# A change to a kernel

A Trainium2 kernel in Tile. Each change is traced through the code before it is run; then its result is given, and at the end why.

## The inputs

From the reference program:

~~~python
D_MODEL = 1024
BATCH = 1
SEQ = 512
DEPTH = 2
HEAD_DIM = 64
N_HEADS = 4
BRANCH_WIDTH = N_HEADS * HEAD_DIM
N_BRANCHES = 4
Q_BLOCK = 128
RMS_EPS = 1e-6
DSW_PATTERNS = ((128, 1), (512, 4), (2048, 16))
MLA_Q_RANK = 192
MLA_KV_RANK = 128
MLA_NOPE_DIM = 64
MLA_ROPE_DIM = 32
MLA_V_DIM = 64
ROPE_THETA = 10000.0
NSA_CMP_BLOCK = 32
NSA_CMP_STRIDE = 16
NSA_CMP_HIDDEN = 128
NSA_SEL_BLOCK = 64
NSA_TOP_N = 16
NSA_WINDOW = 512
NSA_KV_DIM = 64
NSA_FORCE_SCORE = 1e9
N_ALIBI_HEADS = 8
D_IN = sum(w for _, w in IN_SPLITS)
kernel_name = "hybrid_gated_dilated_mla_nsa_stickbreaking"
_drawn_inputs = setup_inputs
def setup_inputs(seed: int = 0) -> dict:
    key = jax.random.key(seed)
    ks = jax.random.split(key, 18)
    f32 = jnp.float32
    def nrm(k, shape, fan_in):
        return jax.random.normal(k, shape, f32) * (fan_in ** -0.5)
    def gain(k, shape):
        return 1.0 + 0.05 * jax.random.normal(k, shape, f32)
    return {
        "x": jax.random.normal(ks[0], (BATCH, SEQ, D_MODEL), f32),
        "norm_g": gain(ks[1], (DEPTH, D_MODEL)),
        "w_in": nrm(ks[2], (DEPTH, D_MODEL, D_IN), D_MODEL),
        "mla_q_norm": gain(ks[3], (DEPTH, MLA_Q_RANK)),
        "mla_w_uq": nrm(ks[4], (DEPTH, MLA_Q_RANK, N_HEADS * (MLA_NOPE_DIM + MLA_ROPE_DIM)), MLA_Q_RANK),
        "mla_kv_norm": gain(ks[5], (DEPTH, MLA_KV_RANK)),
        "mla_w_ukv": nrm(ks[6], (DEPTH, MLA_KV_RANK, N_HEADS * (MLA_NOPE_DIM + MLA_V_DIM)), MLA_KV_RANK),
        "nsa_pos": 0.1 * jax.random.normal(ks[7], (DEPTH, 2, NSA_CMP_BLOCK, NSA_KV_DIM), f32),
        "nsa_w1": nrm(ks[8], (DEPTH, 2, NSA_CMP_BLOCK * NSA_KV_DIM, NSA_CMP_HIDDEN), NSA_CMP_BLOCK * NSA_KV_DIM),
        "nsa_b1": 0.02 * jax.random.normal(ks[9], (DEPTH, 2, NSA_CMP_HIDDEN), f32),
        "nsa_w2": nrm(ks[10], (DEPTH, 2, NSA_CMP_HIDDEN, NSA_KV_DIM), NSA_CMP_HIDDEN),
        "nsa_b2": 0.02 * jax.random.normal(ks[11], (DEPTH, 2, NSA_KV_DIM), f32),
        "w_branch": nrm(ks[12], (DEPTH, N_BRANCHES, BRANCH_WIDTH, D_MODEL), BRANCH_WIDTH),
        "w_merge": nrm(ks[13], (DEPTH, N_BRANCHES, D_MODEL, D_MODEL), D_MODEL),
        "b_merge": 0.02 * jax.random.normal(ks[14], (DEPTH, N_BRANCHES, D_MODEL), f32),
        "w_out": nrm(ks[15], (DEPTH, D_MODEL, D_MODEL), D_MODEL),
        "final_norm_g": gain(ks[16], (D_MODEL,)),
    }
def setup_inputs(seed=0):
    import zlib
    import numpy as np
    out = dict(_drawn_inputs(seed))
    spreads = {}
    factors = {'mla_q_norm': 8.0,
     'mla_kv_norm': 8.0,
     'nsa_pos': 4.018,
     'nsa_b1': 8.0,
     'nsa_b2': 8.0,
     'b_merge': 8.0}
    for name, (base, spread) in spreads.items():
        noise = np.random.default_rng([zlib.crc32(name.encode()), seed]).standard_normal(out[name].shape)
        drawn = base * np.exp(spread * noise) if base else spread * noise
        out[name] = __import__('jax').numpy.asarray(drawn.astype(out[name].dtype))
    for name, factor in factors.items():
        out[name] = (out[name] * factor).astype(out[name].dtype)
    return out
~~~

## The kernel

This version passes the check below. Parts that the changes do not touch are left out, as marked.

~~~python
import math
from contextlib import ExitStack
import numpy as np
import concourse.bass as bass
import concourse.tile as tile
from concourse import mybir
from concourse._compat import with_exitstack
F32 = mybir.dt.float32
F32R = mybir.dt.float32r
AF = mybir.ActivationFunctionType
OP = mybir.AluOpType
PSUM = bass.MemoryType.PSUM
P = 128
DEPTH, S, D, DIN = 2, 512, 1024, 3564
NT = S // P
KD = D // P
NH, HD = 4, 64
QR, KVR, ROPE = 192, 128, 32
HB = HD + ROPE
# ... lines 20 to 22 left out
SLOPES = [2.0 ** -(i + 1) for i in range(8)]
SLOPES_A, SLOPES_C = SLOPES[0::2], SLOPES[1::2]
COL = {}
# ... lines 26 to 30 left out
    COL[_n] = _o
# ... lines 32 to 35 left out
def shape_constants():
# ... lines 37 to 43 left out
    tab = np.zeros((P, 7, S), f)
    for h in range(NH):
        tab[:, h] = np.where(ok, SLOPES_A[h] * d - logc, BIG)
    tab[:, 4] = np.where(d >= 0, 0.0, BIG)
    tab[:, 5] = np.where(d >= 0, d, BIG)
    tab[:, 6] = np.where(d >= 1, 0.0, -BIG)
    t = np.arange(S).reshape(NT, P).T
# ... lines 51 to 57 left out
    small = np.zeros((P, 128 + 32 + 2), f)
    small[:, :128] = np.eye(P)
    r = np.arange(64)
    small[:64, 128:160] = (r[:, None] % 32 == n[None, :])
    for ch in range(2):
        for h in range(2):
            small[64 * h:64 * h + 64, 160 + ch] = -0.125 / SLOPES_C[2 * ch + h]
    return {"tab": tab, "cmp_tab": cmp_tab, "rope_tab": rope_tab, "small": small}
@with_exitstack
def hybrid_trunk(ctx: ExitStack, tc: tile.TileContext, x, norm_g, w_in, mla_q_norm, mla_w_uq, mla_kv_norm,
                 mla_w_ukv, nsa_pos, nsa_w1, nsa_b1, nsa_w2, nsa_b2, w_branch, w_merge, b_merge, w_out,
                 final_norm_g, tab_d, cmp_tab_d, rope_tab_d, small_d, out):
    nc = tc.nc
    V, A, G, T = nc.vector, nc.scalar, nc.gpsimd, nc.tensor
    const = ctx.enter_context(tc.tile_pool(name="const", bufs=1))
    wp = ctx.enter_context(tc.tile_pool(name="wp", bufs=1))
    sb = ctx.enter_context(tc.tile_pool(name="sb", bufs=1))
    ps = ctx.enter_context(tc.tile_pool(name="ps", bufs=1, space=PSUM))
    dram = ctx.enter_context(tc.tile_pool(name="dram", bufs=1, space=bass.MemoryType.DRAM))
    n_names = [0]
    def mk(pool, shape, dt, tag, bufs):
# ... lines 79 to 85 stand in the diff
        return mk(sb, [P, S], F32, "su", 4)
# ... lines 87 to 93 stand in the diff
        return mk(sb, shape, F32, tag, bufs)
    def ps_d():
        return mk(ps, [P, 512], F32, "pd", 3)
    def ps_s():
        return mk(ps, [P, 512], F32, "pss", 2)
    def ps_t():
        return mk(ps, [P, 512], F32, "pt", 2)
    def ps_o():
        return mk(ps, [P, 512], F32, "po", 1)
    small = const.tile([P, 162], F32, name="small")
    nc.sync.dma_start(small, small_d)
# ... lines 105 to 116 stand in the diff
    x_mid = dram.tile([S, D], F32, name="x_mid")
    hT = [const.tile([P, KD, S], F32R, name=f"hT{i}") for i in range(2)]
    def split(hi, lo, src, scale=None, engine=A):
        if scale is None:
            if engine is A:
                A.activation(hi, src, AF.Copy)
            else:
                engine.tensor_copy(hi, src)
            V.tensor_tensor(lo, src, hi.bitcast(F32), op=OP.subtract)
        else:
            A.activation(hi, src, AF.Copy, scale=scale)
            V.scalar_tensor_tensor(lo, src, scale, hi.bitcast(F32), op0=OP.mult, op1=OP.subtract)
    def mm3(acc, sh, sl, mh, ml, start, stop):
        T.matmul(acc, sh, mh, start=start, stop=False)
        T.matmul(acc, sh, ml, start=False, stop=False)
        T.matmul(acc, sl, mh, start=False, stop=stop)
    def bcast_rows(ap, n):
        return bass.AP(tensor=ap.tensor, offset=ap.offset, ap=[[0, P], [1, n]])
    def row_rstd(sq, n, width=1):
        v = tiny([P, width])
        G.tensor_scalar(v, sq, 1.0 / n, EPS, op0=OP.mult, op1=OP.add)
        r = tiny([P, width])
        G.tensor_tensor(r, v, half_neg.to_broadcast([P, width]), op=OP.pow)
        return r
    half_neg = const.tile([P, 1], F32, name="half_neg")
    G.memset(half_neg, -0.5)
    def norm_tile(xt, g_b):
        sq = tiny([P, 3])
        xn = s4([P, D])
        for i in range(2):
            A.activation(xn[:, 512 * i:512 * i + 512], xt[i], AF.Square, accum_out=sq[:, i:i + 1])
        G.tensor_tensor(sq[:, 2:3], sq[:, 0:1], sq[:, 1:2], op=OP.add)
        r = row_rstd(sq[:, 2:3], D)
        for i in range(2):
            V.scalar_tensor_tensor(xn[:, 512 * i:512 * i + 512], xt[i], r, g_b[:, 512 * i:512 * i + 512],
                                   op0=OP.mult, op1=OP.mult)
        return xn
    def to_hT(xn, t):
        for b in range(2):
            pt = ps_t().rearrange("p (a q) -> p a q", a=4)
            for j in range(4):
                c = 4 * b + j
                T.transpose(pt[:, j, :], xn[:, c * P:(c + 1) * P], ident)
            split(hT[0][:, 4 * b:4 * b + 4, t * P:(t + 1) * P], hT[1][:, 4 * b:4 * b + 4, t * P:(t + 1) * P], pt)
    def wview(w, r0, rows, c0, cols):
        return w[r0:r0 + rows, c0:c0 + cols].rearrange("(k p) c -> p k c", p=P)
    class Group:
        def __init__(self, parts, nk):
            self.nk = nk
            self.st = stage([P, nk, 256])
            for k0, k1, c0, c1, ap in parts:
                nc.sync.dma_start(self.st[:, k0:k1, c0:c1], ap)
        def chunk(self, j):
            hi, lo = w5([P, self.nk, P], F32R), w5([P, self.nk, P], F32R)
            split(hi, lo, self.st[:, :, j * P:(j + 1) * P])
            return hi, lo
    def in_group(l, c0):
        return Group([(0, KD, 0, 256, wview(w_in[l], 0, D, c0, 256))], KD)
    def proj_T(w, acc):
# ... lines 176 to 189 stand in the diff
    def proj_nat(ws, src, t, acc):
        for k in range(KD):
            hi, lo = ws[k // 2]
            tok = slice(t * P, (t + 1) * P)
            mm3(acc, src[0](k)[:, tok], src[1](k)[:, tok], hi[:, k % 2], lo[:, k % 2], k == 0, k == KD - 1)
    h_src = (lambda k: hT[0][:, k], lambda k: hT[1][:, k])
    def qk_unit(q, k, base, rows, qt, width):
        s = ps_s()
        r = slice(base, base + rows)
        tok = slice(qt * P, (qt + 1) * P)
        mm3(s[:, :width], q[0][r, tok], q[1][r, tok], k[0][r, :width], k[1][r, :width], True, True)
        return s
    def softmax_unit(s, table, scale, width, gate=None):
        e = unit_tile()
        st = tiny([P, 3], "stat", 12)
        V.tensor_tensor_reduce(e[:, :width], s[:, :width], table, op0=OP.add, op1=OP.min, scale=scale,
                               scalar=3e38, accum_out=st[:, 0:1])
        A.activation(e[:, :width], e[:, :width], AF.Exp, scale=-1.0, bias=st[:, 0:1], accum_out=st[:, 1:2])
        V.reciprocal(st[:, 2:3], st[:, 1:2])
        if gate is None:
            G.tensor_scalar(e[:, :width], e[:, :width], st[:, 2:3], 1.0, op0=OP.mult, op1=OP.mult)
        else:
            G.tensor_scalar(e[:, :width], e[:, :width], st[:, 2:3], gate, op0=OP.mult, op1=OP.mult)
        return e
    def pv_unit(e, qt, v, acc, half, started, last):
        pt = ps_t().rearrange("p (a q) -> p a q", a=4)
        for kb in range(qt + 1):
            T.transpose(pt[:, kb], e[:, kb * P:(kb + 1) * P], ident)
        pT = pt_tile()
        A.activation(pT[:, :qt + 1], pt[:, :qt + 1], AF.Copy)
        o = acc[64 * half:64 * half + 64, qt * P:(qt + 1) * P]
# ... lines 221 to 233 stand in the diff
        A.activation(y[0][:, c], t, AF.Copy)
        G.tensor_tensor(y[1][:, c], t, y[0][:, c].bitcast(F32), op=OP.subtract)
    def rope_nat(dst1, dst2, x1, x2, shape, cos, sin):
        a, b = tiny(shape, "rope", 4), tiny(shape, "rope", 4)
        G.tensor_tensor(a, x1, cos, op=OP.mult)
        G.tensor_tensor(b, x2, sin, op=OP.mult)
        c, d = tiny(shape, "rope", 4), tiny(shape, "rope", 4)
        G.tensor_tensor(c, x1, sin, op=OP.mult)
# ... lines 242 to 247 stand in the diff
        return g_b
    g_b = None
    for t in range(NT):
        xt = s4([P, D])
        A.dma_start(xt, x_rows[t * P:(t + 1) * P])
        if g_b is None:
            g_b = load_gain(norm_g[0])
        xn = norm_tile((xt[:, :512], xt[:, 512:]), g_b)
        to_hT(xn, t)
    for l in range(DEPTH):
# ... lines 258 to 265 stand in the diff
        cv = sb.tile([P, NT, 140], F32, tag="cv", name=f"cv{l}", bufs=1)
        kpe = sb.tile([P, NT, ROPE], F32, tag="kpe", name=f"kpe{l}", bufs=1)
        for t in range(NT):
            acc = ps_d()
            proj_nat(nb_w, h_src, t, acc[:, :NB_W])
            n_ = s2([P, KPE0])
            A.activation(n_, acc[:, :KPE0], AF.Copy)
# ... lines 273 to 311 stand in the diff
            A.activation(j_[:, :QR], nb[t][:, :QR], AF.Square, scale=(KVR / QR) ** 0.5, accum_out=sq[:, 0:1])
            A.activation(j_[:, QR:], nb[t][:, QR:], AF.Square, accum_out=sq[:, 1:2])
            r = row_rstd(sq, KVR, 2)
            V.scalar_tensor_tensor(nb[t][:, :QR], nb[t][:, :QR], r[:, 0:1], gain[:, :QR], op0=OP.mult, op1=OP.mult)
            V.scalar_tensor_tensor(nb[t][:, QR:], nb[t][:, QR:], r[:, 1:2], gain[:, QR:], op0=OP.mult, op1=OP.mult)
        cq = [s4([HB, 2, S], F32R) for _ in range(2)]
        ckv = s4([P, 2, S], F32R)
        for th in range(2):
            pt = ps_t().rearrange("p (k a q) -> p k a q", k=2, a=2)
            for a in range(2):
                for k in range(2):
                    T.transpose(pt[:HB, k, a], nb[2 * th + a][:, k * HB:(k + 1) * HB], ident)
            tk = slice(2 * th * P, (2 * th + 2) * P)
            split(cq[0][:, :, tk], cq[1][:, :, tk], pt[:HB].rearrange("p k a q -> p k (a q)"))
        pt = ps_t()
# ... lines 327 to 332 stand in the diff
        split(uq[0], uq[1], st[:HB, :, :NH * HB])
        st = stage([P, 512])
        nc.sync.dma_start(st, mla_w_ukv[l])
        ukv = s4([P, 2, 512], F32R)
        split(ukv[:, 0], ukv[:, 1], st)
        cos = rope_tab[:, 0, :, None, :].to_broadcast([P, NT, 2, ROPE // 2])
        sin = rope_tab[:, 1, :, None, :].to_broadcast([P, NT, 2, ROPE // 2])
        kpe_r = sb.tile([P, NT, ROPE], F32, tag="kpe_r", name=f"kpe_r{l}", bufs=1)
        rope_nat(kpe_r[:, :, :16], kpe_r[:, :, 16:], kpe[:, :, :16], kpe[:, :, 16:], [P, NT, 16],
                 rope_tab[:, 0], rope_tab[:, 1])
        qn = [s4([P, NT, 2, HB]) for _ in range(2)]
        kn = [s4([P, NT, 2, HB]) for _ in range(2)]
        v_b = s4([P, NT, 256])
        for t in range(NT):
            tok = slice(t * P, (t + 1) * P)
            acc = ps_d()
            for k in range(2):
                mm3(acc[:, :NH * HB], cq[0][:, k, tok], cq[1][:, k, tok], uq[0][:, k], uq[1][:, k], k == 0, k == 1)
            a4 = acc[:, :NH * HB].rearrange("p (h c) -> p h c", h=NH)
            for pr in range(2):
                A.activation(qn[pr][:, t], a4[:, 2 * pr:2 * pr + 2], AF.Copy)
            acc = ps_d()
            mm3(acc, ckv[:, 0, tok], ckv[:, 1, tok], ukv[:, 0], ukv[:, 1], True, True)
            a4 = acc.rearrange("p (h c) -> p h c", h=NH)
            for pr in range(2):
                V.tensor_copy(kn[pr][:, t, :, :HD], a4[:, 2 * pr:2 * pr + 2, :HD])
            V.tensor_copy(v_b[:, t].rearrange("p (h c) -> p h c", h=NH), a4[:, :, HD:])
        for pr in range(2):
# ... lines 361 to 458 stand in the diff
        acc = ps_d()
        proj_T(grp.chunk(0), acc)
        bt = []
        for s_ in range(2):
            sm = s2([P, 16, 32])
            tokv = acc[64 * s_:64 * s_ + 64].rearrange("p (n q r) -> p r q n", r=2, q=8)
# ... lines 465 to 471 stand in the diff
            V.memset(b_[:, :, 31:64:32].bitcast(F32), 0.0)
            split(b_[:, :, :NCMP], b_[:, :, 32:32 + NCMP], sm[:, :, :NCMP])
            bt.append(b_)
        acc = ps_d()
        proj_T(grp.chunk(1), acc)
        ks, kw = s4([P, 2, S], F32R), s4([P, 2, S], F32R)
        for j, o in ((0, ks), (1, kw)):
            src = acc[64 * j:64 * j + 64]
            for hf in range(2):
                r = slice(64 * hf, 64 * hf + 64)
                split(o[r, 0], o[r, 1], src)
        hid = tiny([P, 2, 32], "hid", 1)
        for s_ in range(2):
            st = stage([P, 16, P])
            nc.sync.dma_start(st, nsa_w1[l, s_].rearrange("(q p) c -> p q c", p=P))
            acc = ps_d()
            for q4 in range(4):
                w_ = s4([P, 4, 2, P], F32R)
                split(w_[:, :, 0], w_[:, :, 1], st[:, 4 * q4:4 * q4 + 4])
                for q in range(4):
                    T.matmul(acc[:64, :256], bt[s_][:, 4 * q4 + q], w_[:, q].rearrange("p a c -> p (a c)"),
                             start=(4 * q4 + q == 0), stop=(4 * q4 + q == 15))
            gs = s2([P, 256])
            A.activation(gs[:64], acc[:64, :256], AF.Copy)
            pt = ps_t()
            T.matmul(pt[:, :32], gs[:64, :P], sel, start=True, stop=False)
            T.matmul(pt[:, :32], gs[:32, P:], ident[:32, :32], start=False, stop=True)
            V.tensor_scalar(hid[:, s_], pt[:, :32], b1[:, s_:s_ + 1], None, op0=OP.add)
        c0 = math.sqrt(2.0 / math.pi)
        u = tiny([P, 64], "gelu", 2)
        hf_ = hid.rearrange("p s n -> p (s n)")
        V.tensor_tensor(u, hf_, hf_, op=OP.mult)
        V.tensor_scalar(u, u, 0.044715, 1.0, op0=OP.mult, op1=OP.add)
        V.tensor_tensor(u, u, hf_, op=OP.mult)
        A.activation(u, u, AF.Tanh, scale=c0)
        V.tensor_scalar(u, u, 0.5, 0.5, op0=OP.mult, op1=OP.add)
        V.tensor_tensor(hf_, u, hf_, op=OP.mult)
        pt = ps_t()
        T.matmul(pt[:, :32], w2k.rearrange("p a d -> p (a d)"), hid[:, 0], start=True, stop=True)
        kc = tiny([P, 2, 32], "kc", 1)
        kcr = sb.tile([P, 2, 32], F32R, tag="kcr", name=f"kcr{l}", bufs=1)
        V.tensor_scalar(kc[:, 0], pt[:, :32], b2k, None, op0=OP.add)
        split(kcr[:, 0], kcr[:, 1], kc[:, 0], engine=V)
        hv4 = tiny([P, NH, 32], "hv4", 1)
        V.tensor_copy(hv4, hid[:, 1][:, None, :].to_broadcast([P, NH, 32]))
        pt = ps_t()
        T.matmul(pt[:, :64], hv4.rearrange("p h n -> p (h n)"), w2v, start=True, stop=True)
        vbd = tiny([P, 2, P], "vbd", 1)
        V.memset(vbd, 0.0)
        for h in range(NH):
            V.tensor_tensor(vbd[32 * h:32 * h + 32, h // 2, 64 * (h % 2):64 * (h % 2) + 64],
                            pt[32 * h:32 * h + 32, :64], b2v[32 * h:32 * h + 32], op=OP.add)
        cg = tiny([P, NT, 12], "cg", 1)
# ... lines 525 to 532 stand in the diff
            for t in range(NT):
                tok = slice(t * P, (t + 1) * P)
                q = c_q[h // 2]
                mm3(sc_[h % 2][:, h // 2, t], q[0][r, tok], q[1][r, tok], kcr[r, 0], kcr[r, 1], True, True)
        ec = unit_tile()
        ecv = ec.rearrange("p (h t n) -> p h t n", h=NH, n=32)
        for h in range(NH):
            V.tensor_tensor(ecv[:, h], sc_[h % 2][:, h // 2], cmp_tab, op=OP.add)
        m16 = tiny([P, NH * NT], "m16", 3)
        e16 = ec.rearrange("p (u n) -> p u n", n=32)
        V.tensor_reduce(m16, e16, axis=mybir.AxisListType.X, op=OP.min)
        V.tensor_scalar(m16, m16, 1e29, None, op0=OP.min)
        V.tensor_tensor(e16, e16, m16[:, :, None].to_broadcast([P, NH * NT, 32]), op=OP.subtract)
        for h in range(NH):
            A.activation(ecv[:, h], ecv[:, h], AF.Exp, scale=-SLOPES_C[h])
        s16 = tiny([P, NH * NT], "m16", 3)
        V.tensor_reduce(s16, e16, axis=mybir.AxisListType.X, op=OP.add)
        V.tensor_scalar(s16, s16, 1e-30, None, op0=OP.max)
        r16 = tiny([P, NH * NT], "m16", 3)
        V.reciprocal(r16, s16)
        V.tensor_tensor(r16.rearrange("p (h t) -> p t h", h=NH), r16.rearrange("p (h t) -> p t h", h=NH),
                        cgv[:, :, :, 0], op=OP.mult)
        pc = s2([P, NT, NH, 32])
        for h in range(NH):
            V.tensor_tensor(pc[:, :, h], ecv[:, h],
                            r16[:, h * NT:(h + 1) * NT, None].to_broadcast([P, NT, 32]), op=OP.mult)
        pt = ps_t()
        for t in range(NT):
            T.transpose(pt[:, t * P:(t + 1) * P], pc[:, t].rearrange("p h n -> p (h n)"), ident)
        pcT = s2([P, S])
        A.activation(pcT, pt, AF.Copy)
        y[2] = new_y()
        for pr in range(2):
            acc = ps_o()
            T.matmul(acc, vbd[:, pr], pcT, start=True, stop=False, skip_group_check=True)
            for qt in range(NT):
                w = (qt + 1) * P
                for part, kt, v0 in ((1, ks, 0), (2, kw, 64)):
                    es = []
# ... lines 572 to 609 stand in the diff
            src = (x_rows if l == 0 else x_mid)[t * P:(t + 1) * P]
            xh = [unit_tile(), s2([P, S])]
            for hf in range(2):
                A.dma_start(xh[hf], src[:, 512 * hf:512 * hf + 512])
            xs.append(xh)
# ... lines 615 to 621 stand in the diff
                xh = xs[t][hf]
                V.tensor_tensor(xh, acc, xh, op=OP.add)
                if hf == 1:
                    rows = slice(t * P, (t + 1) * P)
                    if not last:
                        for i in range(2):
                            A.dma_start(x_mid[rows, 512 * i:512 * i + 512], xs[t][i])
                    xn = norm_tile(xs[t], g_b)
                    if last:
                        nc.sync.dma_start(out_rows[rows], xn)
                    else:
                        to_hT(xn, t)
_INS = ["x", "norm_g", "w_in", "mla_q_norm", "mla_w_uq", "mla_kv_norm", "mla_w_ukv", "nsa_pos", "nsa_w1",
        "nsa_b1", "nsa_w2", "nsa_b2", "w_branch", "w_merge", "b_merge", "w_out", "final_norm_g"]
_OUTS = [((1, 512, 1024), "float32")]
def kernel(**inputs):
    import concourse.bacc as _bacc
    from concourse.bass_utils import run_bass_kernel_spmd as _run
    nc = _bacc.Bacc("TRN2", target_bir_lowering=False, num_devices=1)
    arrays, args = {}, []
    named = [(n, np.ascontiguousarray(inputs[n])) for n in _INS] + list(shape_constants().items())
    for name, a in named:
        arrays[f"in_{name}_dram"] = a
        args.append(nc.dram_tensor(f"in_{name}_dram", a.shape, mybir.dt.from_np(a.dtype), kind="ExternalInput").ap())
    for i, (shape, dtype) in enumerate(_OUTS):
        dt = mybir.dt.from_np(np.dtype(dtype))
        args.append(nc.dram_tensor(f"out_{i}_dram", shape, dt, kind="ExternalOutput").ap())
# ... lines 649 to 652 left out
~~~

## The check

Each version is built for the chip and then run in the instruction-level simulator with its race detector on. The run must end, and the outputs must be finite and agree with the reference within bounds. A version can fail by a data race, a semaphore race, a deadlock, NaN or inf, wrong values, a read of memory that it has not written, or a refusal by the build. The simulator fills memory that was never written with NaN and refuses most reads of bytes that still belong to an earlier tile. Tile gives a tile its slot at its first write; tiles of one tag take their slots in the order in which the code first writes them, while other ready work may be reordered; a deadlock over slots is found when the kernel is built. The race detector takes semaphore waits and drains, with what follows from them, as order. Queue order serves between TensorE's matmuls and transposes, except in the row-tile case below; on another engine it does not order a compute instruction's write after an earlier compute instruction's read, whatever the distance. It also counts as data races, when nothing orders them, two engines on one PSUM bank and 32-partition quadrant, reads included; two matmuls from different row tiles of one tiling mode into one bank and quadrant; and two Pool instructions in which different Q7 cores both read or both write the same 16 partitions, the cores being counted from each operand's start partition. A wait on an engine's compute instruction covers its earlier compute instructions. Most reads of SBUF or PSUM bytes last written under another tensor's name are refused, padding included.

## Change 1, to the kernel above

~~~diff
--- before.py
+++ after.py
@@ -79,7 +79,7 @@
         n_names[0] += 1
         return pool.tile(list(shape), dt, tag=tag, name=f"{tag}_{n_names[0]}", bufs=bufs)
     def s4(shape, dt=F32):
-        return mk(sb, shape, dt, "s4", 14)
+        return mk(sb, shape, dt, "s4", 19)
     def s2(shape, dt=F32):
         return mk(sb, shape, dt, "s2", 6)
     def unit_tile():
@@ -87,7 +87,7 @@
     def pt_tile():
         return mk(sb, [P, NT, P], F32, "pt", 3)
     def w5(shape, dt=F32):
-        return mk(wp, shape, dt, "w5", 9)
+        return mk(wp, shape, dt, "w5", 6)
     def stage(shape):
         return mk(wp, shape, F32, "stage", 2)
     def tiny(shape, tag="tiny", bufs=16):
@@ -105,12 +105,12 @@
     ident = small[:, :128]
     sel = small[:64, 128:160]
     cscale = small[:, 160:162]
-    tab = const.tile([P, 7, S], F32, name="tab")
+    tab = const.tile([P, 3, S], F32, name="tab")
     cmp_tab = const.tile([P, NT, 32], F32, name="cmp_tab")
     rope_tab = const.tile([P, 2, NT, ROPE // 2], F32, name="rope_tab")
     def load_tables():
         A.dma_start(rope_tab, rope_tab_d)
-        A.dma_start(tab, tab_d)
+        A.dma_start(tab, tab_d[:, NH:])
         A.dma_start(cmp_tab, cmp_tab_d)
     x_rows = x.rearrange("b s d -> (b s) d")
     out_rows = out.rearrange("b s d -> (b s) d")
@@ -176,14 +176,14 @@
         hi, lo = w
         for k in range(KD):
             mm3(acc, hi[:, k], lo[:, k], hT[0][:, k], hT[1][:, k], k == 0, k == KD - 1)
-    def natural_weights(parts, width, alloc=None):
+    def natural_weights(parts, width, mixed=False):
         out_ = []
         for q in range(2):
             st = stage([P, 4, width])
             for c0, c1, w, wc in parts:
                 nc.sync.dma_start(st[:, :, c0:c1], wview(w, q * 512, 512, wc, c1 - c0))
             for r in range(2):
-                hi, lo = ((alloc or s4)([P, 2, width], F32R) for _ in range(2))
+                hi, lo = ((w5 if mixed and r else s4)([P, 2, width], F32R) for _ in range(2))
                 split(hi, lo, st[:, 2 * r:2 * r + 2])
                 out_.append((hi, lo))
         return out_
@@ -221,13 +221,6 @@
         for kb in range(qt + 1):
             T.matmul(o, v(kb), pT[:, kb], start=(kb == 0 and not started), stop=(kb == qt and last),
                      skip_group_check=True)
-    def gate_silu(ps_list):
-        g = s4([P, 2, S])
-        for c, a in enumerate(ps_list):
-            th = s2([P, S])
-            A.activation(th, a, AF.Tanh, scale=0.5)
-            V.scalar_tensor_tensor(g[:, c], th, 1.0, a, op0=OP.add, op1=OP.mult)
-        return g
     def finish_pair(acc, g, y, c):
         t = s2([P, S])
         V.scalar_tensor_tensor(t, acc, 0.5, g[:, c], op0=OP.mult, op1=OP.mult)
@@ -242,6 +235,41 @@
         G.tensor_tensor(d, x2, cos, op=OP.mult)
         G.tensor_tensor(dst1, a, b, op=OP.subtract)
         G.tensor_tensor(dst2, c, d, op=OP.add)
+    posT, bmT = [], []
+    for l in range(DEPTH):
+        pos_st = tiny([32, P], "pos", 1)
+        A.dma_start(pos_st, nsa_pos[l].rearrange("s (q r) d -> (s q) (r d)", r=2))
+        bm_st = tiny([32, P], "bms", 1)
+        nc.sync.dma_start(bm_st, b_merge[l].rearrange("i (c p) -> (i c) p", p=P))
+        posT.append(tiny([P, 32], "posT", 2))
+        bmT.append(tiny([P, 32], "bmT", 2))
+        pt = ps_t()
+        T.transpose(pt[:, :32], pos_st, ident[:32, :32])
+        T.transpose(pt[:, 32:64], bm_st, ident[:32, :32])
+        V.tensor_copy(posT[l], pt[:, :32])
+        A.activation(bmT[l], pt[:, 32:64], AF.Copy, scale=0.5)
+    def merge_branch(l, i, yb, acc_m, first, mT):
+        for cp in range(4):
+            grp = Group([(0, KD, 0, 256, wview(w_merge[l, i], 0, D, 256 * cp, 256)),
+                         (KD, KD + 2, 0, 256, wview(w_branch[l, i], 0, 256, 256 * cp, 256))], KD + 2)
+            for j in range(2):
+                c = 2 * cp + j
+                w = grp.chunk(j)
+                pg = ps_d()
+                proj_T(w, pg)
+                th = s2([P, S])
+                A.activation(th, pg, AF.Tanh, scale=0.5, bias=bmT[l][:, 8 * i + c:8 * i + c + 1])
+                pb = ps_d()
+                for k in range(2):
+                    mm3(pb, w[0][:, KD + k], w[1][:, KD + k], yb[0][:, k], yb[1][:, k], k == 0, k == 1)
+                am = acc_m[cp][:, j]
+                if first:
+                    V.scalar_tensor_tensor(am, th, 1.0, pb, op0=OP.add, op1=OP.mult)
+                else:
+                    V.scalar_tensor_tensor(th, th, 1.0, pb, op0=OP.add, op1=OP.mult)
+                    G.tensor_tensor(am, am, th, op=OP.add)
+                if mT is not None:
+                    split(mT[0][cp][:, j], mT[1][cp][:, j], am, scale=0.5)
     def load_gain(ap):
         g_b = s4([P, D])
         A.dma_start(g_b, bcast_rows(ap, D))
@@ -258,8 +286,8 @@
         nb_w = natural_weights([(0, 352, w_in[l], COL["b_cq"]), (352, 416, w_in[l], COL["c_vs"]),
                                 (416, NB_W, w_in[l], COL["c_vw"])], NB_W)
         gain = const.tile([P, QR + KVR], F32, name=f"gain{l}", tag="gain")
-        A.dma_start(gain[:, :QR], bcast_rows(mla_q_norm[l], QR))
-        A.dma_start(gain[:, QR:], bcast_rows(mla_kv_norm[l], KVR))
+        nc.sync.dma_start(gain[:, :QR], bcast_rows(mla_q_norm[l], QR))
+        nc.sync.dma_start(gain[:, QR:], bcast_rows(mla_kv_norm[l], KVR))
         if l == 0:
             load_tables()
         nb = []
@@ -273,39 +301,6 @@
             V.tensor_copy(kpe[:, t], acc[:, KPE0:KPE0 + ROPE])
             V.tensor_copy(cv[:, t], acc[:, VS0:NB_W])
             nb.append(n_)
-        na_w = natural_weights([(0, 256, w_in[l], COL["a_v"]), (256, 512, w_in[l], COL["d_v"])], 512)
-        v_ad = [s4([P, NT, 256]) for _ in range(2)]
-        for t in range(NT):
-            acc = ps_d()
-            proj_nat(na_w, h_src, t, acc)
-            A.activation(v_ad[0][:, t], acc[:, :256], AF.Copy)
-            V.tensor_copy(v_ad[1][:, t], acc[:, 256:])
-        def qk_chunks(name, scale):
-            grp = in_group(l, COL[name])
-            res = []
-            for c in range(2):
-                acc = ps_d()
-                proj_T(grp.chunk(c), acc)
-                o = s4([P, 2, S], F32R)
-                sc = scale(c) if callable(scale) else scale
-                split(o[:, 0], o[:, 1], acc, scale=sc)
-                res.append((o[:, 0], o[:, 1]))
-            return res
-        def gate_chunks(name):
-            grp = in_group(l, COL[name])
-            accs = []
-            g = s4([P, 2, S])
-            for c in range(2):
-                acc = ps_d()
-                proj_T(grp.chunk(c), acc)
-                th = s2([P, S])
-                A.activation(th, acc, AF.Tanh, scale=0.5)
-                V.scalar_tensor_tensor(g[:, c], th, 1.0, acc, op0=OP.add, op1=OP.mult)
-            return g
-        def new_y():
-            return s4([P, 2, S], F32R), s4([P, 2, S], F32R)
-        a_q = qk_chunks("a_q", -0.125)
-        a_k = qk_chunks("a_k", None)
         for t in range(NT):
             sq = tiny([P, 2])
             j_ = s2([P, KPE0])
@@ -327,6 +322,13 @@
         for t in range(NT):
             T.transpose(pt[:, t * P:(t + 1) * P], nb[t][:, QR:], ident)
         split(ckv[:, 0], ckv[:, 1], pt)
+        na_w = natural_weights([(0, 256, w_in[l], COL["a_v"]), (256, 512, w_in[l], COL["d_v"])], 512)
+        v_ad = [s4([P, NT, 256]) for _ in range(2)]
+        for t in range(NT):
+            acc = ps_d()
+            proj_nat(na_w, h_src, t, acc)
+            A.activation(v_ad[0][:, t], acc[:, :256], AF.Copy)
+            V.tensor_copy(v_ad[1][:, t], acc[:, 256:])
         st = stage([P, 2, 512])
         nc.sync.dma_start(st[:HB, :, :NH * HB], mla_w_uq[l].rearrange("(k p) c -> p k c", p=HB))
         uq = [s4([HB, 2, NH * HB], F32R) for _ in range(2)]
@@ -361,98 +363,126 @@
             pe = qn[pr][:, :, :, HD:]
             rope_nat(pe[:, :, :, :16], pe[:, :, :, 16:], pe[:, :, :, :16], pe[:, :, :, 16:], [P, NT, 2, 16], cos, sin)
             G.tensor_copy(kn[pr][:, :, :, HD:], kpe_r[:, :, None, :].to_broadcast([P, NT, 2, ROPE]))
-        y = {}
-        def attention(name, units, g_chunk):
-            pass
-        def pair_softmax(qc, kc, vf, acc, rows_base, tabf, scales):
+        def qk_chunk(grp, c, scale):
+            acc = ps_d()
+            proj_T(grp.chunk(c), acc)
+            o = s4([P, 2, S], F32R)
+            split(o[:, 0], o[:, 1], acc, scale=scale)
+            return o[:, 0], o[:, 1]
+        def gate_chunks(name):
+            grp = in_group(l, COL[name])
+            g = s4([P, 2, S])
+            for c in range(2):
+                acc = ps_d()
+                proj_T(grp.chunk(c), acc)
+                th = s2([P, S])
+                A.activation(th, acc, AF.Tanh, scale=0.5)
+                V.scalar_tensor_tensor(g[:, c], th, 1.0, acc, op0=OP.add, op1=OP.mult)
+            return g
+        def new_y():
+            return s4([P, 2, S], F32R), s4([P, 2, S], F32R)
+        def pair_softmax(qc, kc, vf, acc, rows, tabf):
             for qt in range(NT):
                 w = (qt + 1) * P
                 es = []
                 for h in range(2):
-                    s = qk_unit(qc(h), kc(h), rows_base(h)[0], rows_base(h)[1], qt, w)
-                    es.append(softmax_unit(s, tabf(h)[:, S - w:], scales(h), w))
+                    s = qk_unit(qc(h), kc(h), *rows(h), qt, w)
+                    es.append(softmax_unit(s, tabf(h)[:, S - w:], 1.0, w))
                 for h in range(2):
                     pv_unit(es[h], qt, lambda kb, h=h: vf(h, kb), acc, h, False, True)
+        y = {}
+        tab_a = []
+        for pr in range(2):
+            t_ = s4([P, 2, S])
+            nc.sync.dma_start(t_, tab_d[:, 2 * pr:2 * pr + 2])
+            tab_a.append(t_)
+        gq_, gk_ = in_group(l, COL["a_q"]), in_group(l, COL["a_k"])
+        a_q, a_k = [], []
+        for c in range(2):
+            a_q.append(qk_chunk(gq_, c, -0.125))
+            a_k.append(qk_chunk(gk_, c, None))
+        mark = tc.cur_priority
         ga = gate_chunks("a_gate")
-        y[0] = new_y()
-        for pr in range(2):
-            acc = ps_o()
-            pair_softmax(lambda h: a_q[pr], lambda h: a_k[pr],
-                         lambda h, kb: v_ad[0][:, kb, (2 * pr + h) * 64:(2 * pr + h + 1) * 64], acc,
-                         lambda h: (64 * h, 64), lambda h: tab[:, 2 * pr + h], lambda h: 1.0)
-            finish_pair(acc, ga, y[0], pr)
-        d_q = qk_chunks("d_q", 0.125)
         gb = gate_chunks("b_gate")
-        y[1] = new_y()
-        for pr in range(2):
-            qT, kT = [], []
-            for src, dst, sc in ((qn[pr], qT, -float(HB) ** -0.5), (kn[pr], kT, None)):
-                for h in range(2):
-                    pt = ps_t()
-                    for t in range(NT):
-                        T.transpose(pt[:HB, t * P:(t + 1) * P], src[:, t, h], ident)
-                    o = s4([HB, 2, S], F32R)
-                    split(o[:, 0], o[:, 1], pt[:HB], scale=sc)
-                    dst.append((o[:, 0], o[:, 1]))
-            acc = ps_o()
-            pair_softmax(lambda h: qT[h], lambda h: kT[h],
-                         lambda h, kb: v_b[:, kb, (2 * pr + h) * 64:(2 * pr + h + 1) * 64], acc,
-                         lambda h: (0, HB), lambda h: tab[:, 4], lambda h: 1.0)
-            finish_pair(acc, gb, y[1], pr)
-        d_k = qk_chunks("d_k", None)
+        with tc.high_priority(offset=tc.cur_priority - mark):
+            y[0] = new_y()
+            for pr in range(2):
+                acc = ps_o()
+                pair_softmax(lambda h: a_q[pr], lambda h: a_k[pr],
+                             lambda h, kb: v_ad[0][:, kb, (2 * pr + h) * 64:(2 * pr + h + 1) * 64], acc,
+                             lambda h: (64 * h, 64), lambda h: tab_a[pr][:, h])
+                finish_pair(acc, ga, y[0], pr)
+            y[1] = new_y()
+            for pr in range(2):
+                qT, kT = [], []
+                for src, dst, sc in ((qn[pr], qT, -float(HB) ** -0.5), (kn[pr], kT, None)):
+                    for h in range(2):
+                        pt = ps_t()
+                        for t in range(NT):
+                            T.transpose(pt[:HB, t * P:(t + 1) * P], src[:, t, h], ident)
+                        o = s4([HB, 2, S], F32R)
+                        split(o[:, 0], o[:, 1], pt[:HB], scale=sc)
+                        dst.append((o[:, 0], o[:, 1]))
+                acc = ps_o()
+                pair_softmax(lambda h: qT[h], lambda h: kT[h],
+                             lambda h, kb: v_b[:, kb, (2 * pr + h) * 64:(2 * pr + h + 1) * 64], acc,
+                             lambda h: (0, HB), lambda h: tab[:, 0])
+                finish_pair(acc, gb, y[1], pr)
+        gq_, gk_ = in_group(l, COL["d_q"]), in_group(l, COL["d_k"])
+        d_q, d_k = [], []
+        for c in range(2):
+            d_q.append(qk_chunk(gq_, c, 0.125))
+            d_k.append(qk_chunk(gk_, c, None))
+        mark = tc.cur_priority
         gd = gate_chunks("d_gate")
-        y[3] = new_y()
-        OFF = [0, 128, 384, 768, 1280]
-        for pr in range(2):
-            z = [w5([P, 1280]) for _ in range(2)]
-            e = [w5([P, 1280]) for _ in range(2)]
-            for qt in range(NT):
-                w = (qt + 1) * P
-                for h in range(2):
-                    s = qk_unit(d_q[pr], d_k[pr], 64 * h, 64, qt, w)
-                    V.tensor_tensor(z[h][:, OFF[qt]:OFF[qt + 1]], s[:, :w], tab[:, 6, S - w:], op=OP.add)
-            for h in range(2):
-                V.tensor_scalar(e[h], z[h], 30.0, None, op0=OP.min)
-                A.activation(e[h], e[h], AF.Exp)
-            for h in range(2):
-                A.activation(e[h], e[h], AF.Ln, bias=1.0)
-            acc = ps_o()
-            for h in range(2):
-                V.tensor_tensor(e[h], z[h], e[h], op=OP.max)
-                for qt in range(NT):
-                    o0, o1 = OFF[qt], OFF[qt + 1]
-                    er = e[h][:, o0:o1][:, ::-1]
-                    V.tensor_tensor_scan(er, er, er, 0.0, op0=OP.add, op1=OP.bypass)
-                V.tensor_tensor(z[h], z[h], e[h], op=OP.subtract)
-                A.activation(z[h], z[h], AF.Exp)
-                for qt in range(NT):
-                    pv_unit(z[h][:, OFF[qt]:OFF[qt + 1]], qt,
-                            lambda kb, h=h: v_ad[1][:, kb, (2 * pr + h) * 64:(2 * pr + h + 1) * 64],
-                            acc, h, False, True)
-            finish_pair(acc, gd, y[3], pr)
-        pos_st = tiny([32, P], "pos", 1)
-        A.dma_start(pos_st, nsa_pos[l].rearrange("s (q r) d -> (s q) (r d)", r=2))
-        bm_st = tiny([32, P], "bms", 1)
-        A.dma_start(bm_st, b_merge[l].rearrange("i (c p) -> (i c) p", p=P))
-        posT = tiny([P, 32], "posT", 1)
-        bmT = tiny([P, 32], "bmT", 2)
-        pt = ps_t()
-        T.transpose(pt[:, :32], pos_st, ident[:32, :32])
-        T.transpose(pt[:, 32:64], bm_st, ident[:32, :32])
-        V.tensor_copy(posT, pt[:, :32])
-        A.activation(bmT, pt[:, 32:64], AF.Copy, scale=0.5)
+        acc_m = [s4([P, 2, S]) for _ in range(4)]
+        merge_branch(l, 0, y[0], acc_m, True, None)
+        with tc.high_priority(offset=tc.cur_priority - mark):
+            y[3] = new_y()
+            for pr in range(2):
+                ze = [(s4([P, 2, 512]), s4([P, 2, 512]), s2([P, 2, 256])) for _ in range(2)]
+                place = ((1, 384, 512), (2, 0, 256), (1, 0, 384), (0, 0, 512))
+                def part(i, qt, h):
+                    j, c0, c1 = place[qt]
+                    return ze[i][j][:, h, c0:c1]
+                for qt in (3, 2, 0, 1):
+                    w = (qt + 1) * P
+                    for h in range(2):
+                        s = qk_unit(d_q[pr], d_k[pr], 64 * h, 64, qt, w)
+                        V.tensor_tensor(part(0, qt, h), s[:, :w], tab[:, 2, S - w:], op=OP.add)
+                for j in range(3):
+                    V.tensor_scalar(ze[1][j], ze[0][j], 30.0, None, op0=OP.min)
+                    A.activation(ze[1][j], ze[1][j], AF.Exp)
+                for j in range(3):
+                    A.activation(ze[1][j], ze[1][j], AF.Ln, bias=1.0)
+                for j in range(3):
+                    V.tensor_tensor(ze[1][j], ze[0][j], ze[1][j], op=OP.max)
+                    for qt in range(NT):
+                        if place[qt][0] == j:
+                            for h in range(2):
+                                er = part(1, qt, h)[:, ::-1]
+                                V.tensor_tensor_scan(er, er, er, 0.0, op0=OP.add, op1=OP.bypass)
+                    V.tensor_tensor(ze[0][j], ze[0][j], ze[1][j], op=OP.subtract)
+                    A.activation(ze[0][j], ze[0][j], AF.Exp)
+                acc = ps_o()
+                for qt in (3, 2, 0, 1):
+                    for h in range(2):
+                        pv_unit(part(0, qt, h), qt,
+                                lambda kb, h=h: v_ad[1][:, kb, (2 * pr + h) * 64:(2 * pr + h + 1) * 64],
+                                acc, h, False, True)
+                finish_pair(acc, gd, y[3], pr)
         b1 = tiny([P, 2], "b1", 1)
-        A.dma_start(b1, nsa_b1[l].rearrange("s p -> p s"))
+        nc.sync.dma_start(b1, nsa_b1[l].rearrange("s p -> p s"))
         b2k = tiny([P, 1], "b2k", 1)
         for hf in range(2):
-            A.dma_start(b2k[64 * hf:64 * hf + 64], nsa_b2[l, 0].rearrange("(d o) -> d o", o=1))
+            nc.sync.dma_start(b2k[64 * hf:64 * hf + 64], nsa_b2[l, 0].rearrange("(d o) -> d o", o=1))
         b2v = tiny([P, 64], "b2v", 1)
-        A.dma_start(b2v, bcast_rows(nsa_b2[l, 1], 64))
+        nc.sync.dma_start(b2v, bcast_rows(nsa_b2[l, 1], 64))
         w2k = tiny([P, 2, 64], "w2k", 1)
         w2v = tiny([P, 64], "w2v", 1)
         for hf in range(2):
-            A.dma_start(w2k[:, hf], nsa_w2[l, 0])
-        A.dma_start(w2v, nsa_w2[l, 1])
+            nc.sync.dma_start(w2k[:, hf], nsa_w2[l, 0])
+        nc.sync.dma_start(w2v, nsa_w2[l, 1])
         grp = Group([(0, KD, 0, 128, wview(w_in[l], 0, D, COL["c_kc"], 128)),
                      (0, KD, 128, 192, wview(w_in[l], 0, D, COL["c_ks"], 64)),
                      (0, KD, 192, 256, wview(w_in[l], 0, D, COL["c_kw"], 64))], KD)
@@ -465,7 +495,7 @@
             for r in range(2):
                 for qh in range(2):
                     src = tokv[:, r, :, qh:qh + NCMP]
-                    pos = posT[64 * r:64 * r + 64, 16 * s_ + 8 * qh:16 * s_ + 8 * qh + 8, None]
+                    pos = posT[l][64 * r:64 * r + 64, 16 * s_ + 8 * qh:16 * s_ + 8 * qh + 8, None]
                     V.tensor_tensor(sm[64 * r:64 * r + 64, 8 * qh:8 * qh + 8, :NCMP], src,
                                     pos.to_broadcast([64, 8, NCMP]), op=OP.add)
             b_ = s4([P, 16, 64], F32R)
@@ -525,8 +555,13 @@
         A.activation(cg, cv[:, :, 128:], AF.Tanh, scale=0.5)
         V.tensor_scalar(cg, cg, 0.5, 0.5, op0=OP.mult, op1=OP.add)
         cgv = cg.rearrange("p t (h j) -> p t h j", j=3)
-        c_q = qk_chunks("c_q", lambda c: cscale[:, c:c + 1])
+        gq_ = in_group(l, COL["c_q"])
+        c_q = [qk_chunk(gq_, c, cscale[:, c:c + 1]) for c in range(2)]
+        mark = tc.cur_priority
         gc = gate_chunks("c_gate")
+        merge_branch(l, 1, y[1], acc_m, False, None)
+        prio = tc.high_priority(offset=tc.cur_priority - mark)
+        prio.__enter__()
         sc_ = [ps_s()[:, :256].rearrange("p (h t n) -> p h t n", h=2, n=32) for _ in range(2)]
         for h in range(NH):
             r = slice(64 * (h % 2), 64 * (h % 2) + 64)
@@ -572,38 +607,15 @@
                     for h in range(2):
                         hh = 2 * pr + h
                         s = qk_unit(c_q[pr], (kt[:, 0], kt[:, 1]), 64 * h, 64, qt, w)
-                        es.append(softmax_unit(s, tab[:, 5, S - w:], SLOPES_C[hh], w,
+                        es.append(softmax_unit(s, tab[:, 1, S - w:], SLOPES_C[hh], w,
                                                gate=cgv[:, qt, hh, part:part + 1]))
                     for h in range(2):
                         pv_unit(es[h], qt, lambda kb: cv[:, kb, v0:v0 + 64], acc, h, True, part == 2)
             finish_pair(acc, gc, y[2], pr)
-        acc_m = [s4([P, 2, S]) for _ in range(4)]
-        mT = None
-        order = (0, 1, 3, 2)
-        for n_, i in enumerate(order):
-            if n_ == 3:
-                mT = [[s4([P, 2, S], F32R) for _ in range(4)] for _ in range(2)]
-            for cp in range(4):
-                grp = Group([(0, KD, 0, 256, wview(w_merge[l, i], 0, D, 256 * cp, 256)),
-                             (KD, KD + 2, 0, 256, wview(w_branch[l, i], 0, 256, 256 * cp, 256))], KD + 2)
-                for j in range(2):
-                    c = 2 * cp + j
-                    w = grp.chunk(j)
-                    ga_ = ps_d()
-                    proj_T(w, ga_)
-                    th = s2([P, S])
-                    A.activation(th, ga_, AF.Tanh, scale=0.5, bias=bmT[:, 8 * i + c:8 * i + c + 1])
-                    pb = ps_d()
-                    for k in range(2):
-                        mm3(pb, w[0][:, KD + k], w[1][:, KD + k], y[i][0][:, k], y[i][1][:, k], k == 0, k == 1)
-                    am = acc_m[cp][:, j]
-                    if n_ == 0:
-                        V.scalar_tensor_tensor(am, th, 1.0, pb, op0=OP.add, op1=OP.mult)
-                    else:
-                        V.scalar_tensor_tensor(th, th, 1.0, pb, op0=OP.add, op1=OP.mult)
-                        G.tensor_tensor(am, am, th, op=OP.add)
-                    if n_ == 3:
-                        split(mT[0][cp][:, j], mT[1][cp][:, j], am, scale=0.5)
+        prio.__exit__(None, None, None)
+        merge_branch(l, 3, y[3], acc_m, False, None)
+        mT = [[s4([P, 2, S], F32R) for _ in range(4)] for _ in range(2)]
+        merge_branch(l, 2, y[2], acc_m, False, mT)
         last = l == DEPTH - 1
         xs = []
         for t in range(NT):
@@ -615,7 +627,7 @@
         g_b = load_gain(final_norm_g if last else norm_g[l + 1])
         m_src = (lambda k: mT[0][k // 2][:, k % 2], lambda k: mT[1][k // 2][:, k % 2])
         for hf in range(2):
-            ws = natural_weights([(0, 512, w_out[l], 512 * hf)], 512, w5)
+            ws = natural_weights([(0, 512, w_out[l], 512 * hf)], 512, True)
             for t in range(NT):
                 acc = ps_d()
                 proj_nat(ws, m_src, t, acc)
~~~

### Trace

1. Hunks in order.
 - `s4` 14 to 19 slots, `w5` 9 to 6.
 - `tab` shrinks to [P, 3, S] and loads from `tab_d[:, NH:]`.
 - `natural_weights` takes `mixed`: r=0 pairs from `s4`, r=1 pairs from `w5`.
 - `gate_silu` is removed.
 - Position and merge-bias transposes move ahead of the layers, with tags `posT` and `bmT` at two slots.
 - `merge_branch` is new. The gain DMAs move to sync.
 - `na_w`/`v_ad` move after `ckv`.
 - `qk_chunk` alternates q and k groups. Head tables move to `tab_a` in `s4`.
 - Attention blocks sit under `tc.high_priority`. Branch d uses `ze` tiles.
 - Small loads move to sync; `posT[l]`, `c_q`, `tab[:, 1]`, the place of the merges and the last `natural_weights` call change.

2. Space. The largest `s4` tile is [P, 2, 512] F32, 4096 bytes, so five more slots add 20480. The largest `w5` tile is [P, 10, 128], 5120 bytes, so three fewer slots return 15360. `tab` goes from 7·512·4 = 14336 to 6144 and returns 8192. `posT` gains one 128-byte slot. The sum is −2944 bytes. `ze` in `s2` is [P, 2, 256] = 2048, the size of [P, S]. No new overflow.

3. Does `s4` ever need more than 19 live tiles in code order?
 - `nb_w` takes 8, which die after the first t loop.
 - `cq` 2 and `ckv` 1 make 3; `na_w` 8 makes 11; `v_ad` 2 makes 13; with `na_w` gone, 5.
 - `uq` 2, `ukv` 1, `qn` 2, `kn` 2, `v_b` 1 make 13. After that loop `cq`, `ckv`, `uq`, `ukv` die: 7.
 - `tab_a` 2 makes 9, `a_q`/`a_k` 13, `ga` 14, `gb` 15, `y[0]` 17.
 - After branch a: `v_ad[1]`, `qn`, `kn`, `v_b`, `gb`, `y[0]` = 9.
 - Branch b, pr=0: four q/k tiles make at most 13 and `y[1]` at most 15. pr=1 stays within 13. At the end 5 remain.

4. The count through d:
 - `d_q`/`d_k` make 9, `gd` 10, `acc_m` 14, and `y[0]` dies after `merge_branch(l, 0, ...)`: 12.
 - pr=0: `ze` takes 4 from `s4`, 16; `y[3]` makes 18.
 - pr=1: the old four die and four come, 18. That is the peak and fits 19.
 - Left: `y[1]` 2, `acc_m` 4, `y[3]` 2 = 8.

5. The count through c and the end. `bt` 2, `ks`/`kw` 2, `w_` 1 make 13; then 10; `c_q` and `gc` 13; merge 1 frees `y[1]`, 11; `y[2]` 13. After c, 8. Merge 3 frees `y[3]`: 6. `mT` 8 makes at most 14, then 8 remain. `g_b` 9, `ws` 4 from `s4` 13, `xn` 14. No overrun.

6. Other tags. `w5`: a chunk takes two, and the last `natural_weights` holds 2·2 = 4 of 6. `stage`: `gq_` and `gk_` hold exactly two, and the next group follows both `chunk(1)` calls. `s2`: four `nb` plus `j_` is 5; `ze` holds 2 plus `t`; `pcT` plus `t` is 2. `xs` holds four `su` and four `s2`, and `ws` uses no `s2`. `po`, `pd`, `pss`, `pt` stay at 1, 3, 2, 2 banks.

7. Can raised priority make a cycle? The blocks mainly take `su`, `pss`, `pt`, `po`, `s2` and `s4`. Each tag is first written in code order, so the earliest unfinished instruction only competes with tiles written earlier in code. Steps 3 to 6 show those tiles' accessors end before it needs a slot. The earliest instruction can therefore always proceed, whatever priority does with other work. The exact meaning of `tc.cur_priority` and `high_priority(offset=...)` is not printed and the Trainium skill does not say; the `__enter__`/`__exit__` pair is balanced on one straight path.

8. Table indices. `tab_d[:, 4:]` holds old 4, 5, 6 as 0, 1, 2. Branch b reads `tab[:, 0]`, c reads `tab[:, 1]`, d reads `tab[:, 2, S - w:]`. All match. `tab_a[pr][:, h]` is source row 2·pr+h, as before. `load_tables()` still runs in layer 0 before the readers.

9. Does `ze` hold unwritten bytes when `V.tensor_scalar(ze[1][j], ze[0][j], 30.0, ...)` reads whole tiles? `place`: qt=3 fills tile 0, 0:512; qt=2 fills tile 1, 0:384; qt=0 fills tile 1, 384:512; qt=1 fills tile 2, 0:256. Widths are 512, 384, 128, 256 = (qt+1)·128, for both h. Complete coverage, and all four qt precede the read. `ze[1]` is wholly written by `tensor_scalar`.

10. Branch d arithmetic. Per j: max, then scans over parts with `place[qt][0] == j` (j=0: qt 3; j=1: qt 0 and 2; j=2: qt 1), each on a 2-D reversed [P, w] view, initial 0.0. Then subtract and Exp over the tile. Each of the eight rows is scanned once and none crosses a part boundary. `pv_unit(part(0, qt, h), ...)` slices kb up to qt, within w.

11. PSUM in d. Order qt = 3, 2, 0, 1 changes which group starts first in `acc`. The skill's PSUM page says `first_mm` clears bits over the bank and the quadrants written, keeping data. Half h covers its own two quadrants, and every (qt, h) group finishes before the next start in that half, since Tile keeps same-bank accesses of one tensor in order. So no partial sum is cleared. The q·k matmuls on rows 0-63 and 64-127 write separate `ps_s` tiles, and a reused slot awaits its Vector reader.

12. Hoisted setup. `pos_st` and `bm_st` have one slot; layer 1's DMA waits for layer 0's transpose, which needs only `small` and those loads, all issued earlier. `posT` and `bmT` have two slots for two tiles, and none is requested later. The two transposes share a bank without accumulating; the Vector and Scalar reads of that bank are serialized by Tile.

13. `merge_branch`. Branch 0 uses `first=True`, so `am` is written before any add. Calls run 0, 1, 3, 2, the old `order`. `mT` comes only with branch 2, after `am` is complete. The bias column 8·i+c of `bmT[l]` runs to 31. The Vector form `(th + 1) * pb` has one PSUM input; the Pool add has only SBUF operands on all partitions.

14. Names. `rows(h)` gives `(64 * h, 64)` or `(0, HB)`, which fits `qk_unit(q, k, base, rows, qt, width)`. `qk_chunks` and `gate_silu` have no printed caller left. `new_y` and `y` are defined before use. Lambdas over `pr` are used inside the same trip. `c_q` passes `cscale[:, c:c + 1]`, as the old lambda did. The moved DMAs keep shapes, and their readers come later under the same tile names.

15. Weighing. No fault is met. The riskiest new access is the `s4` allocation for `ze` beside `acc_m` and `y[3]`; 18 live tiles against `mk(sb, shape, dt, "s4", 19)` close it. The riskiest read is whole-tile `ze[0][j]`, closed by `place`. What remains open is the builder's handling of the priority scopes. The forecast is a pass.

Verdict before the run: it passes the check (chance of passing: 84 in 100).

### Result

The version passed the check.

## Why change 1 passed

A near version deadlocked:

~~~text
DeadlockException: Deadlock detected!
Tile stage_900_4593 (needed by I-4594, InstDMACopy from kernel.py::184) is waiting for a slot of tag 'stage' of pool 'wp' (bufs=2); all of that tag's slots are held by stage_886_4469, stage_895_4583.
Tile w5_889_4475 (needed by I-4477, InstActivation from kernel.py::122) is waiting for a slot of tag 'w5' of pool 'wp' (bufs=6); all of that tag's slots are held by w5_882_4461, w5_883_4462, w5_884_4465, w5_885_4466, w5_887_4471, w5_888_4472.
Tile pd_894_4557 (needed by I-4558, InstMatmult from kernel.py::130) is waiting for a slot of tag 'pd' of pool 'ps' (bufs=3); all of that tag's slots are held by pd_891_4479, pd_892_4505, pd_893_4531.
[cut]
~~~

From that version to this one:

~~~diff
--- before.py
+++ after.py
@@ -177,5 +177,5 @@
         for k in range(KD):
             mm3(acc, hi[:, k], lo[:, k], hT[0][:, k], hT[1][:, k], k == 0, k == KD - 1)
-    def natural_weights(parts, width, alloc=None):
+    def natural_weights(parts, width, mixed=False):
         out_ = []
         for q in range(2):
@@ -184,5 +184,5 @@
                 nc.sync.dma_start(st[:, :, c0:c1], wview(w, q * 512, 512, wc, c1 - c0))
             for r in range(2):
-                hi, lo = ((alloc or s4)([P, 2, width], F32R) for _ in range(2))
+                hi, lo = ((w5 if mixed and r else s4)([P, 2, width], F32R) for _ in range(2))
                 split(hi, lo, st[:, 2 * r:2 * r + 2])
                 out_.append((hi, lo))
@@ -628,5 +628,5 @@
         m_src = (lambda k: mT[0][k // 2][:, k % 2], lambda k: mT[1][k // 2][:, k % 2])
         for hf in range(2):
-            ws = natural_weights([(0, 512, w_out[l], 512 * hf)], 512, w5)
+            ws = natural_weights([(0, 512, w_out[l], 512 * hf)], 512, True)
             for t in range(NT):
                 acc = ps_d()
~~~

The pass turns on `w5` in the output projection. The change cuts it from 9 slots to 6, while `natural_weights` makes 2·2·2 = 8 weight tiles. All eight stay live together: `proj_nat` reads `ws[k // 2]` for k 0 to 7, and the four `t` trips reuse the same `ws`.

`(w5 if mixed and r else s4)` puts the two r=1 pairs, 4 tiles, in `w5`, and 4 in `s4`. There the code-order count at that place is `g_b` 1, `mT` 8, weights 4, `xn` 1: 14 of 19.

The near version passed `w5` as `alloc`, asking all eight of six slots. Its message shows that: `w5_889_4475`, the seventh weight tile, waits on six held ones. They cannot be released before `proj_nat` finishes, and `proj_nat` needs the last pair. The waits on `pd_894_4557` and `stage_900_4593` likely follow: three accumulators unable to finish, and stage 886 with its last half not split.

The kernel before the change passed `w5` too, but 9 slots held the eight. The deciding rule, that tiles held at once by one consumer must fit the tag's slots, comes from the code and the message. Tile finds this while building, so nothing reached a chip.

The trace in hindsight. The forecast was right. Step 6 decided it: "holds 2·2 = 4 of 6" is the count that the near version exceeds with 8 of 6. Step 5's 14 covers the `s4` share.

Step 4 is false at "the old four die and four come, 18": `d_q[0]` and `d_k[0]` also die after pr=0, so pr=1 counts 12 − 2 + 2 + 4 = 16; 18 is at most pr=0's count. The bound of 19 is unaffected. Step 3's 17 and step 5's 13 at `y[2]` overcount in the same way: `finish_pair` makes the first write of `y[0]` after the last reads of `a_q[0]`, `a_k[0]` and `tab_a[0]`, and that of `y[2]` after the last read of `c_q[0]`, so both figures are only upper bounds.

Step 15 ranked `ze` as the riskiest allocation, while the near run broke on `w5`. Step 7's open doubt on the priority scopes is settled for this build only: no slot deadlock arose.

To carry over. When a change cuts a tag's slots, count for every helper that allocates from it the tiles one consumer holds together, including callers that pass the allocator as an argument; here eight weight tiles were divided between `w5` and `s4`.
